# A change to a kernel

A Trainium2 kernel in raw Bass for eight cores. Each change is traced through the code before it is run; then its result is given, and at the end why.

## The inputs

From the reference program:

~~~python
D_MODEL = 1024
BATCH = 1
SEQ = 2048
DEPTH = 1
N_META = 16
GRID_W = 64
D_ATTN = D_MODEL // 2
N_HEADS = 8
N_KV_HEADS = 2
HEAD_DIM = D_ATTN // N_HEADS
KV_GROUP = N_HEADS // N_KV_HEADS
D_KV = N_KV_HEADS * HEAD_DIM
ROPE_AXIS_PAIRS = HEAD_DIM // 4
ROPE_THETA = 10000.0
Q_BLOCK = 128
D_POOL = D_MODEL // 2
POOL_WINDOWS = (2, 4, 8, 16)
N_POOL_GROUPS = len(POOL_WINDOWS)
POOL_GROUP = D_POOL // N_POOL_GROUPS
D_MIX = D_ATTN + D_POOL
D_IN = D_ATTN + 2 * D_KV + D_POOL
D_FF = -(-8 * D_MODEL // (3 * 256)) * 256
EPS = 1e-6
kernel_name = "hybrid_gqa_axialrope_multiscale_pool_swiglu"
_drawn_inputs = setup_inputs
def setup_inputs(seed: int = 0) -> dict:
    key = jax.random.key(seed)
    ks = jax.random.split(key, 14)
    f32 = jnp.float32
    def gain(k, shape):
        return 1.0 + 0.05 * jax.random.normal(k, shape, f32)
    return {
        "x": jax.random.normal(ks[0], (BATCH, SEQ, D_MODEL), f32),
        "meta_tokens": jax.random.normal(ks[1], (N_META, D_MODEL), f32),
        "norm_mix": gain(ks[2], (DEPTH, D_MODEL)),
        "w_in": jax.random.normal(ks[3], (DEPTH, D_MODEL, D_IN), f32) * D_MODEL ** -0.5,
        "q_norm": gain(ks[4], (DEPTH, HEAD_DIM)),
        "k_norm": gain(ks[5], (DEPTH, HEAD_DIM)),
        "attn_out_norm": gain(ks[6], (DEPTH, D_ATTN)),
        "w_pool": jax.random.normal(ks[7], (DEPTH, N_POOL_GROUPS, POOL_GROUP, POOL_GROUP), f32) * POOL_GROUP ** -0.5,
        "pool_scale": gain(ks[8], (DEPTH, D_POOL)),
        "w_out": jax.random.normal(ks[9], (DEPTH, D_MIX, D_MODEL), f32) * D_MIX ** -0.5,
        "norm_ffn": gain(ks[10], (DEPTH, D_MODEL)),
        "w_ffn_in": jax.random.normal(ks[11], (DEPTH, D_MODEL, 2 * D_FF), f32) * D_MODEL ** -0.5,
        "w_ffn_down": jax.random.normal(ks[12], (DEPTH, D_FF, D_MODEL), f32) * D_FF ** -0.5,
        "norm_final": gain(ks[13], (D_MODEL,)),
    }
def setup_inputs(seed=0):
    import zlib
    import numpy as np
    out = dict(_drawn_inputs(seed))
    spreads = {}
    factors = {}
    for name, (base, spread) in spreads.items():
        noise = np.random.default_rng([zlib.crc32(name.encode()), seed]).standard_normal(out[name].shape)
        drawn = base * np.exp(spread * noise) if base else spread * noise
        out[name] = __import__('jax').numpy.asarray(drawn.astype(out[name].dtype))
    for name, factor in factors.items():
        out[name] = (out[name] * factor).astype(out[name].dtype)
    return out
~~~

## The kernel

This version passes the check below. Parts that the changes do not touch are left out, as marked.

~~~python
from contextlib import ExitStack
import numpy as np
import concourse.bass as bass
import concourse.mybir as mybir
F32 = mybir.dt.float32
F32R = mybir.dt.float32r
ACT = mybir.ActivationFunctionType
ALU = mybir.AluOpType
AX = mybir.AxisListType
CORES = 8
P = 128
D = 1024
SEQ = 2048
META = 16
GRID_W = 64
HEADS, KV, HD = 8, 2, 64
HG = HEADS // KV
DA = HEADS * HD
DKV = KV * HD
DP = 512
GROUPS = 4
WINDOWS = (2, 4, 8, 16)
DFF = 2816
EPS = 1e-6
ROPE_THETA = 10000.0
L = META + SEQ
KT = D // P
OWN = SEQ // CORES
HALO = max(WINDOWS) // 2
EXT = META + 2 * HALO
XO = OWN + EXT
UW = OWN + 2 * HALO
CT = OWN // P
REST = CORES - 1
NT = SEQ // P
NKT = NT + 1
PAIRS = CORES + 1
FT = DFF // P
W_TILES = KT + 3 * FT
ROUNDED = 4
RAW = 8
def split_hi(act, hi, src, scale=1.0):
    return act.activation(hi, src, ACT.Copy, scale=scale)
def matmul3(pe, out, st_hi, st_lo, mv_hi, mv_lo, start, stop):
    pe.matmul(out, st_hi, mv_hi, start=start, stop=False)
    pe.matmul(out, st_hi, mv_lo, start=False, stop=False)
    return pe.matmul(out, st_lo, mv_hi, start=False, stop=stop)
class Shared:
    pass
def project(nc, m, a):
    with ExitStack() as ctx:
        sb = lambda n, s, d=F32: ctx.enter_context(nc.sbuf_tensor(n, s, d))
        sem = lambda n: ctx.enter_context(nc.semaphore(n))
        ident, ones, eps, ps = m.ident, m.ones, m.eps, m.ps
        X_RING, T_RING, W_RAW, W_RING, X_PAIRS = ROUNDED, 4, 8, 4, 4
        OWN_PARTS, PART = 4, KT // 4
# ... lines 57 to 107 left out
        NORMS, KTURN, U = 2, 3, 4
        NORMS_AT = KT // 2 + 1
        ORDER = (0, CORES, *range(1, CORES))
        TILES = (0, 1, NT, *range(CT, NT))
        FIRST = 2
        def tiles(i):
            return (0, 1) if i == 0 else (NT,) if i == 1 else (CT * (i - 1), CT * (i - 1) + 1)
        def tiles_until(i):
            return sum(len(tiles(j)) for j in range(i + 1))
        def width(t):
            return P if t < NT else EXT
        def rows(i):
            return META if i == 1 else P
        def keys(i):
            p = ORDER[i]
            return slice(p * OWN, p * OWN + (META if i == 1 else OWN))
        def own(t):
            return t < CT or t == NT
        def columns(t):
            c0 = t * P if t < CT else OWN
            return slice(c0, c0 + width(t))
        def x_pair(t):
            return t // CT - 1
        def raw_tile(t):
            return x_raw[:, slot_of(x_pair(t)), :, t % CT * P:(t % CT + 1) * P]
        def slot_of(c):
            return (c + 2) % X_PAIRS
        def hi_lo(t):
            if own(t):
                return xo_hi[:, :, columns(t)], xo_lo[:, :, columns(t)]
            return x_hi[:, (t - CT) % X_RING], x_lo[:, (t - CT) % X_RING]
        def part(x, i):
            return x[:, i * PART:(i + 1) * PART, :]
        block = ctx.enter_context(nc.Block(no_gpsimd_drain=True))
        @block.sync
        def _(sp):
            half = KT // 2
            def load_w(w):
                if w >= W_RAW:
                    sp.wait_ge(w_lo_done, w - W_RAW + 1)
                sp.dma_start(w_raw[:, w % W_RAW, :], a["w_qu"][w]).then_inc(w_in[w % W_RAW], 16)
            def load_tokens(n):
                t, r = TILES[n], width(TILES[n])
                if n >= T_RING:
                    sp.wait_ge(ss_done, n - T_RING + 1)
                sp.dma_start(x_tok[0:r, n % T_RING, :], a["x_tok"][t * P:t * P + r]).then_inc(tok_in[n % T_RING], 16)
            def load_x(c):
                if c in (2, 3):
                    sp.wait_ge(w_lo_done, (3 if c == 2 else 4) * W_RAW // 2)
                elif c >= X_PAIRS:
                    sp.wait_ge(x_lo_even, c - X_PAIRS + 1)
                    sp.wait_ge(x_lo_odd, c - X_PAIRS + 1)
                sp.dma_start(x_raw[:, slot_of(c)], a["x_rest"][c]).then_inc(x_in[slot_of(c)], 16)
            sp.dma_start(g_in[:], a["norm_mix"]).then_inc(g_in_in, 16)
            for i in range(OWN_PARTS):
                sp.dma_start(part(m.x_own, i), part(a["x_own"], i)).then_inc(own_in[i], 16)
                for w in range(PART * i, PART * (i + 1)):
                    load_w(w)
            sp.dma_start(ident[:], a["ident"]).then_inc(const_in, 16)
            for i, g in enumerate(("q_norm", "k_norm")):
                sp.dma_start(g_qk[:, i, :], a[g].unsqueeze(0).broadcast_to([P, HD])).then_inc(const_in, 16)
            load_tokens(0)
            load_tokens(1)
            sp.dma_start(rope[:, 0:CT], a["rope"][:, 0:CT]).then_inc(rope_in[0], 16)
            load_tokens(2)
            for w in range(KT, KT + 4):
                load_w(w)
            for h in range(2):
                sp.dma_start(wkv_raw[:, h * half:(h + 1) * half, :], a["w_kv"][:, h * half:(h + 1) * half, :]).then_inc(wkv_in[h], 16)
            for w in range(KT + 4, 2 * KT):
                load_w(w)
            load_x(0)
            load_tokens(3)
            load_x(1)
            sp.dma_start(rope[:, CT:], a["rope"][:, CT:]).then_inc(rope_in[1], 16)
            load_tokens(4)
            for c in range(2, REST):
                load_x(c)
                load_tokens(2 * c + 1)
                load_tokens(2 * c + 2)
            for n in range(2 * REST + 1, NKT):
                load_tokens(n)
        @block.scalar
        def _(act):
            def split_own(i):
                act.wait_ge(own_in[i], 16)
                split_hi(act, part(xo_hi, i), part(m.x_own, i)).then_inc(xo_hi_done, 1)
            def split_w(w):
                act.wait_ge(w_in[w % W_RAW], 16 * (w // W_RAW + 1))
                if w >= W_RING:
                    act.wait_ge(w_used, w - W_RING + 1)
                split_hi(act, w_hi[w % W_RING], w_raw[:, w % W_RAW, :], g_in[:, w % KT:w % KT + 1]).then_inc(w_hi_done, 1)
            def split_kv(k):
                act.wait_ge(wkv_in[2 * k // KT], 16)
                split_hi(act, wkv_hi[:, k, :], wkv_raw[:, k, :], g_in[:, k:k + 1]).then_inc(wkv_hi_done, 1)
            def split(t):
                c = x_pair(t)
                act.wait_ge(x_in[slot_of(c)], 16 * (c // X_PAIRS + 1))
                if t - X_RING >= CT:
                    act.wait_ge(kv_done, TILES.index(t - X_RING) + 1)
                split_hi(act, hi_lo(t)[0], raw_tile(t)).then_inc(x_hi_done, 1)
            def square(n):
                r, x = width(TILES[n]), x_tok[:, n % T_RING, :]
                act.wait_ge(tok_in[n % T_RING], 16 * (n // T_RING + 1))
                act.activation(x[0:r], x[0:r], ACT.Square, accum_out=ss[0:r, n:n + 1]).then_inc(ss_done, 1)
            def deviations(i):
                n0, n1, r = tiles_until(i) - len(tiles(i)), tiles_until(i), width(tiles(i)[0])
                act.wait_ge(ss_done, n1)
                act.activation(sd[0:r, n0:n1], ss[0:r, n0:n1], ACT.Sqrt, scale=1.0 / D, bias=eps[0:r]).then_inc(sd_done, 1)
            def evacuate(i):
                r = rows(i)
# ... lines 219 to 229 left out
            def head_norm(i):
                n = KV * len(tiles(i))
                act.wait_ge(ssh_done, i + 1)
                act.activation(sdh[0:rows(i), 0:n], ssh[0:rows(i), 0:n], ACT.Sqrt, scale=1.0 / HD,
                               bias=eps[0:rows(i)]).then_inc(head_sd, 1)
            def key_hi(i):
                w = keys(i).stop - keys(i).start
                act.wait_ge(kt_done, i + 1)
                split_hi(act, m.k_st[0:HD, :, keys(i)],
                         ps[0:HD, KTURN, :].rearrange("p (g n) -> p g n", g=KV)[:, :, 0:w]).then_inc(k_hi_done, 1)
            def query_copy():
                act.wait_ge(w_used, KT)
                act.wait_ge(rs_done, 1)
                for j in range(CT):
                    act.activation(q_sb[:, j], ps[:, j, :], ACT.Copy, scale=rs[:, j:j + 1]).then_inc(q_copied, 1)
            def query_norm(j):
                act.wait_ge(q_ssh_done, j + 1)
                act.activation(sdq[:], ssq[:], ACT.Sqrt, scale=1.0 / HD, bias=eps[:]).then_inc(q_head_sd, 1)
            act.wait_ge(m.consts_set, 2)
            act.activation(sd[:, 0:1], eps[:], ACT.Copy)
# ... lines 250 to 277 left out
            act.wait_ge(rsb_done, 1)
            act.copy(rs_b[:], ps[:, NORMS, 0:XO]).then_inc(rsb_copied, 1)
            query_norm(0)
            split(CT + 1)
# ... lines 282 to 304 left out
        def _(dve):
            steps = [0]
            def link(ins):
                steps[0] += 1
                ins.then_inc(dve_step, 1)
                dve.wait_ge(dve_step, steps[0])
            def split_own(i):
                dve.wait_ge(xo_hi_done, i + 1)
                dve.tensor_tensor(part(xo_lo, i), part(m.x_own, i), part(xo_hi, i).bitcast(F32), ALU.subtract).then_inc(xo_lo_done, 1)
            def split_w(w):
                dve.wait_ge(w_hi_done, w + 1)
                dve.scalar_tensor_tensor(w_lo[w % W_RING], w_raw[:, w % W_RAW, :], g_in[:, w % KT:w % KT + 1],
                                         w_hi[w % W_RING].bitcast(F32), ALU.mult, ALU.subtract).then_inc(w_lo_done, 1)
            def split_kv(k):
                dve.wait_ge(wkv_hi_done, k + 1)
                dve.scalar_tensor_tensor(wkv_lo[:, k, :], wkv_raw[:, k, :], g_in[:, k:k + 1], wkv_hi[:, k, :].bitcast(F32),
                                         ALU.mult, ALU.subtract).then_inc(wkv_lo_done, 1)
            def split(t):
                dve.wait_ge(x_hi_done, t - CT + 1)
                hi, lo = hi_lo(t)
                dve.tensor_tensor(lo, raw_tile(t), hi.bitcast(F32), ALU.subtract).then_inc(x_lo_even, 1)
            def norms(i):
                n0, n1, r = tiles_until(i) - len(tiles(i)), tiles_until(i), width(tiles(i)[0])
                dve.wait_ge(sd_done, i + 1)
                dve.reciprocal(rs[0:r, n0:n1], sd[0:r, n0:n1]).then_inc(rs_done, 1)
            def rotate(out, other, src, table, r, n, heads):
                half = HD // 2
# ... lines 332 to 340 left out
            def key_sums(i):
                n, r = len(tiles(i)), rows(i)
                dve.wait_ge(k_sq_done, i + 1)
                dve.tensor_reduce(ssh[0:r, 0:n * KV], k_sq[0:r, 0:n, :].rearrange("p t (g n) -> p (t g) n", g=KV),
                                  AX.X, ALU.add).then_inc(ssh_done, 1)
            def key_post(i):
# ... lines 347 to 358 left out
                dve.tensor_tensor(k_tok[0:r, i % 2, 0:n].rearrange("p t g n -> p (t g) n"),
                                  t1[0:r, 0:n * DKV].rearrange("p (h n) -> p h n", n=HD),
                                  rsh[0:r, 0:n * KV].unsqueeze(2).broadcast_to([r, n * KV, HD]), ALU.mult).then_inc(k_post, 1)
            def key_lo(i):
                w = keys(i).stop - keys(i).start
                dve.wait_ge(k_hi_done, i + 1)
                dve.tensor_tensor(m.k_st[HD:P, :, keys(i)], ps[0:HD, KTURN, :].rearrange("p (g n) -> p g n", g=KV)[:, :, 0:w],
                                  m.k_st[0:HD, :, keys(i)].bitcast(F32), ALU.subtract).then_inc(k_lo_done, 1)
            def query_rotate(j):
# ... lines 368 to 375 left out
                dve.wait_ge(q_head_sd, j + 1)
                dve.reciprocal(rsq[:], sdq[:]).then_inc(q_turn_done, 1)
            def pool_input():
                dve.wait_ge(rsb_copied, 1)
                dve.wait_ge(w_used, 2 * KT)
                before, after = OWN + META, OWN + META + HALO
                for u0, c0, n in ((0, before, HALO), (HALO, 0, OWN), (HALO + OWN, after, HALO)):
                    dve.tensor_tensor(m.u_sb[:, :, u0:u0 + n], ps[:, U:U + GROUPS, c0:c0 + n],
                                      rs_b[:, c0:c0 + n].unsqueeze(1).broadcast_to([P, GROUPS, n]), ALU.mult).then_inc(m.u_ready, 1)
            q_other = m.u_sb[:].rearrange("p g n -> p (g n)")[:, 0:DA]
            dve.memset(eps[:], EPS).then_inc(m.consts_set, 1)
            dve.memset(ones[:], 1.0).then_inc(m.consts_set, 1)
            dve.memset(m.v_hi[:, :, :, HD:].bitcast(F32), 1.0).then_inc(m.v_ones_set, 1)
            dve.wait_ge(g_in_in, 16)
# ... lines 390 to 429 left out
        def _(pool):
            def split(t):
                pool.wait_ge(x_hi_done, t - CT + 1)
                hi, lo = hi_lo(t)
                pool.tensor_tensor(lo, raw_tile(t), hi.bitcast(F32), ALU.subtract).then_inc(x_lo_odd, 1)
            def key_gain(i):
# ... lines 436 to 439 left out
                k = kv_sb[0:r, i % 2, 0, 0:n]
                pool.tensor_tensor(k_sq[0:r, 0:n, :], k, k, ALU.mult).then_inc(k_sq_done, 1)
                pool.wait_ge(k_sq_done, i + 1)
                k4 = k.rearrange("p t (g n) -> p t g n", g=KV)
                g = g_qk[0:r, 1, :].unsqueeze(1).unsqueeze(1).broadcast_to([r, n, KV, HD])
                pool.tensor_tensor(k4, k4, g, ALU.mult).then_inc(k_gain_done, 1)
            def values(i):
                n, r = len(tiles(i)), rows(i)
                at = slice(tiles(i)[0], tiles(i)[0] + n)
                v = kv_sb[0:r, i % 2, 1, 0:n].rearrange("p t (g n) -> p g t n", g=KV)
                if i == 0:
                    pool.wait_ge(m.v_ones_set, 1)
                pool.tensor_copy(m.v_hi[0:r, :, at, 0:HD], v).then_inc(v_hi_done, 1)
                pool.wait_ge(v_hi_done, i + 1)
                pool.tensor_tensor(m.v_lo[0:r, :, at], v, m.v_hi[0:r, :, at, 0:HD].bitcast(F32), ALU.subtract).then_inc(v_lo_done, 1)
            def query_gain(j):
                pool.wait_ge(q_copied, j + 1)
                if j:
                    pool.wait_ge(q_ssh_done, j)
                pool.tensor_tensor(q_sq[:], q_sb[:, j], q_sb[:, j], ALU.mult).then_inc(q_sq_done, 1)
                pool.wait_ge(q_sq_done, j + 1)
                q = q_sb[:, j].rearrange("p (h n) -> p h n", n=HD)
                pool.tensor_tensor(q, q, g_qk[:, 0, :].unsqueeze(1).broadcast_to([P, HEADS, HD]), ALU.mult).then_inc(q_gain_done, 1)
            def query_out(j):
                pool.wait_ge(q_turn_done, j + 1)
# ... lines 465 to 474 left out
            for n, t in enumerate((0, 1, NT)):
                r = width(t)
                pool.tensor_scalar(rs_diag[0:r, columns(t)], ident[0:r, 0:r], rs[0:r, n:n + 1], None, ALU.mult).then_inc(diag_done, 1)
            query_gain(0)
            split(CT + 1)
# ... lines 480 to 491 left out
        def _(pe):
            def queries(k):
                pe.wait_ge(w_lo_done, k + 1)
                if k % PART == 0:
                    pe.wait_ge(xo_lo_done, k // PART + 1)
                for j in range(CT):
                    t = slice(j * P, (j + 1) * P)
                    last = matmul3(pe, ps[:, j, :], xo_hi[:, k, t], xo_lo[:, k, t], w_hi[k % W_RING], w_lo[k % W_RING],
                                   k == 0, k == KT - 1)
                last.then_inc(w_used, 1)
            def pool_input(k):
                w = KT + k
                pe.wait_ge(w_lo_done, w + 1)
                for f in range(GROUPS):
                    c = slice(f * P, (f + 1) * P)
                    last = matmul3(pe, ps[:, U + f, 0:XO], w_hi[w % W_RING][:, c], w_lo[w % W_RING][:, c],
                                   xo_hi[:, k, :], xo_lo[:, k, :], k == 0, k == KT - 1)
                last.then_inc(w_used, 1)
# ... lines 510 to 537 left out
            for k in range(KT):
                pool_input(k)
                if k == NORMS_AT:
                    pe.wait_ge(diag_done, 3)
                    for t in (0, 1, NT):
                        r = width(t)
                        last = pe.matmul(ps[:, NORMS, columns(t)], ones[0:r, :], rs_diag[0:r, columns(t)], start=True, stop=True)
                    last.then_inc(rsb_done, 1)
            for i in range(PAIRS):
                for j in range(len(tiles(i))):
                    keys_values(i, j)
                if i >= 2:
                    turn_keys(i - 2)
            turn_keys(PAIRS - 2)
            turn_keys(PAIRS - 1)
def attend_and_feed(nc, m, a):
    W = HG * P
    ROW = 2 * HD
    HALF = SEQ // 2
    CHUNKS = 2 * HG
    SCALE = HD ** -0.5
    RING, P_RING = 9, 7
    LAG = 5
    CHUNK_AT = (1, 3, 4, 6, 7, 9, 10, 12)
    OUT_AT, TAIL_AT, Q2_AT = 7, 8, 15
    POOL_FROM = 8
    FIRST_AT = 10
    MAP_AT, Y_COPY_AT, Y_HI_AT, Y_SQ_AT = 1, 2, (4, 5, 6, 7), (4, 7, 10)
    STEPS = CT * KV
    VALUES, MISC = m.VALUES, 7
    HI = 4
    OUT_PAIRS = KT // 2
    POOL_OUT = (0, 1, 2)
    TILE_AT = {t: w for w, t in enumerate(stream_order())}
    X2_SUMS, OUT_SUMS, UP, WIDE = 3, 2, 2, 4
    MIX_SUMS = 7
    UP_X2 = X2_SUMS - UP
    SUMS_AT = 1
    ATTENTION, POOLING = 0, 1
    POOL_CUTS = (3, 4)
    LAST = GROUPS // 2
    with ExitStack() as ctx:
        sem = lambda n: ctx.enter_context(nc.semaphore(n))
        ident, ps, q_raw, eps, ones = m.ident, m.ps, m.q_raw, m.eps, m.ones
        with ExitStack() as attention:
            sb = lambda n, s, d=F32: attention.enter_context(nc.sbuf_tensor(n, s, d))
            probs = sb("probs", [P, P_RING, W])
            p_hi = sb("p_hi", [P, RING, W], F32R)
            p_lo = sb("p_lo", [P, RING, W], F32R)
            k_one = sb("k_one", [HD + 1, KV, L], F32R)
            q_hi = sb("q_hi", [P, KV, W], F32R)
            q_lo = sb("q_lo", [HD + 1, KV, W], F32R)
            window_sums = [sb(f"window_sums{j}", [P, UW]) for j in range(2)]
# ... lines 591 to 598 left out
        with ExitStack() as feeding:
            sb = lambda n, s, d=F32: feeding.enter_context(nc.sbuf_tensor(n, s, d))
            mix_hi = sb("mix_hi", [P, GROUPS, OWN], F32R)
            mix_lo = sb("mix_lo", [P, GROUPS, OWN], F32R)
            sq_mix = sb("sq_mix", [P, GROUPS, OWN])
            rs_mix = sb("rs_mix", [P, 2, OWN])
            x2 = sb("x2", [P, KT, OWN])
            h_hi = sb("h_hi", [P, KT, OWN], F32R)
            h_lo = sb("h_lo", [P, KT, OWN], F32R)
            sq_x2 = sb("sq_x2", [P, 2, 2 * OWN])
            o_scaled = sb("o_scaled", [P, GROUPS, OWN])
            sum_x2 = sb("sum_x2", [P, 2 * OWN])
            rs2 = sb("rs2", [P, OWN])
            gate = sb("gate", [P, 2, OWN])
            silu = sb("silu", [P, 2, OWN])
            gu = sb("gu", [P, 2, OWN])
            gu_hi = sb("gu_hi", [P, 3, OWN], F32R)
            gu_lo = sb("gu_lo", [P, 3, OWN], F32R)
            sq_x3 = sb("sq_x3", [P, KT, OWN])
            rs3 = sb("rs3", [P, OWN])
            root = sb("root", [P, 1])
            y_out = sb("y_out", [P, KT, OWN])
        g_mix, g_ffn, g_final = m.g_mix, m.g_ffn, m.g_final
        v_one, v_low = m.v_hi[:, 0].rearrange("p t n -> p (t n)"), m.v_lo[:, 0].rearrange("p t n -> p (t n)")
        w_hi = [m.rounded[:, 3, :], m.k_st[:, 0, 0:D], v_one[:, 0:D], v_low[:, 0:D]]
        w_lo = [m.rounded[:, 2, :], m.k_st[:, 0, D:2 * D], v_one[:, D:2 * D], m.w_over_u[:, 0:D]]
        const_in, windows, pooled = sem("a_const_in"), sem("a_windows"), sem("a_pooled")
        y_done, y_copied, y_hi_done, y_lo_done = sem("a_y_done"), sem("a_y_copied"), sem("a_y_hi_done"), sem("a_y_lo_done")
        sq_y_done, y_summed = sem("a_sq_y_done"), sem("a_y_summed")
        k_copied, ones_set = sem("a_k_copied"), sem("a_ones_set")
        q_turned, q_hi_done, q_lo_done = sem("a_q_turned"), sem("a_q_hi_done"), sem("a_q_lo_done")
        q_max_turned = sem("a_q_max_turned")
        chunk_done, chunk_max = sem("a_chunk_done"), sem("a_chunk_max")
        tail_done, tail_max = sem("a_tail_done"), sem("a_tail_max")
        max_done, neg_max_done = sem("a_max_done"), sem("a_neg_max_done")
        scored, exp_done, hi_done, lo_done = sem("a_scored"), sem("a_exp_done"), sem("a_hi_done"), sem("a_lo_done")
        pool_lo_done = sem("a_pool_lo_done")
        valued, oT_done, rden_done, o_done = sem("a_valued"), sem("a_oT_done"), sem("a_rden_done"), sem("a_o_done")
        w_hi_done, w_lo_done, w_used, pool_cut = sem("f_w_hi_done"), sem("f_w_lo_done"), sem("f_w_used"), sem("f_pool_cut")
        last_rden, last_o = sem("f_last_rden"), sem("f_last_o")
        mix_hi_done, mix_lo_done = sem("f_mix_hi_done"), sem("f_mix_lo_done")
        sq_mix_done, ss_mix_done = sem("f_sq_mix_done"), sem("f_ss_mix_done")
        sd_mix_done, rs_mix_done = sem("f_sd_mix_done"), sem("f_rs_mix_done")
        base_scaled, base_done = sem("f_base_scaled"), sem("f_base_done")
        o_scaled_done, x2_done, sq2_done, sum2_done = (sem("f_o_scaled"), sem("f_x2_done"), sem("f_sq2_done"), sem("f_sum2_done"))
        ss2_done, sd2_done, rs2_done = sem("f_ss2_done"), sem("f_sd2_done"), sem("f_rs2_done")
        h_hi_done, h_lo_done = sem("f_h_hi_done"), sem("f_h_lo_done")
        gate_done, scaled_done = sem("f_gate_done"), sem("f_scaled_done")
        silu_done, gu_done, gu_hi_done, gu_lo_done = sem("f_silu_done"), sem("f_gu_done"), sem("f_gu_hi_done"), sem("f_gu_lo_done")
        down_done, x3_done, sq3_done, ss3_done = sem("f_down_done"), sem("f_x3_done"), sem("f_sq3_done"), sem("f_ss3_done")
        sd3_done, rs3_done, y_out_done, out_store = sem("f_sd3_done"), sem("f_rs3_done"), sem("f_y_out_done"), sem("f_out_store")
        out_scaled, y_out_pool = sem("f_out_scaled"), sem("f_y_out_pool")
        def rows(kt):
            return P if kt < NT else META
        def on_pool(n):
            return n >= POOL_FROM and n % 2 == 0
        def lows(n):
            pool = sum(on_pool(i) for i in range(n + 1))
            return n + 1 - pool, pool
        def wait_low(eng, n):
            if on_pool(n):
                eng.wait_ge(pool_lo_done, lows(n)[1])
            else:
                eng.wait_ge(lo_done, lows(n)[0])
        def low(subtract, eng, s, kt):
            n, r = NKT * s + kt, rows(kt)
            eng.wait_ge(hi_done, n + 1)
            subtract(p_lo[0:r, n % RING, :], probs[0:r, n % P_RING, :], p_hi[0:r, n % RING, :].bitcast(F32),
                     ALU.subtract).then_inc(pool_lo_done if on_pool(n) else lo_done, 1)
        def wait_cut(eng, w):
            if w in POOL_CUTS:
                eng.wait_ge(pool_cut, POOL_CUTS.index(w) + 1)
            else:
                eng.wait_ge(w_lo_done, w + 1 - sum(c < w for c in POOL_CUTS))
        def tokens(h):
            return slice(h * P, (h + 1) * P)
        def pair(b):
            return slice(2 * b, 2 * b + 2)
        def flat(x, b):
            return x[:, pair(b), :].rearrange("p k n -> p (k n)")
        block = ctx.enter_context(nc.Block(no_gpsimd_drain=True))
        @block.sync
        def _(sp):
            def load_w(w):
                if w < 2 * OUT_PAIRS:
                    half = POOLING if w < OUT_PAIRS else ATTENTION
                    src = a["w_stream"][pair(w % OUT_PAIRS), :, half * DP:(half + 1) * DP].rearrange("d p n -> p d n")
                    dst = m.w_raw[:, w % RAW, :].rearrange("p (d n) -> p d n", d=2)
                else:
                    src, dst = a["w_stream"][w], m.w_raw[:, w % RAW, :]
                sp.dma_start(dst, src).then_inc(m.w_in[w % RAW], 16)
            sp.dma_start(corr[:], a["corr"]).then_inc(const_in, 16)
            sp.dma_start(wp_raw[:], a["w_pool"].rearrange("g p n -> p g n")).then_inc(const_in, 16)
            for dst, src in ((m.g_mix, "mix_norm"), (m.g_ffn, "norm_ffn"), (m.g_final, "norm_final")):
                sp.dma_start(dst[:], a[src]).then_inc(m.gains_in, 16)
            for w in range(RAW):
                load_w(w)
            for w in range(RAW, W_TILES):
                wait_cut(sp, w - RAW)
                load_w(w)
            by_dve = [k for k in range(KT) if k not in POOL_OUT]
            for i, k in enumerate(by_dve):
                if i % 2 == 0 and i + 1 < len(by_dve):
                    continue
                first = by_dve[i - 1] if i % 2 else k
                sp.wait_ge(y_out_done, i + 1)
                sp.dma_start(a["out"][:, first:k + 1, :], y_out[:, first:k + 1, :]).then_inc(out_store, 16)
            for i, k in enumerate(POOL_OUT):
                sp.wait_ge(y_out_pool, len(POOL_OUT) + i + 1)
                sp.dma_start(a["out"][:, k:k + 1, :], y_out[:, k:k + 1, :]).then_inc(out_store, 16)
            sp.wait_ge(out_store, 16 * (len(by_dve) // 2 + len(by_dve) % 2 + len(POOL_OUT)))
        @block.gpsimd
        def _(pool):
            pool.memset(k_one[HD:HD + 1].bitcast(F32), 1.0).then_inc(ones_set, 1)
            pool.wait_ge(ones_set, 1)
            pooling_windows(pool, m, window_sums, corr, wp_raw, const_in, windows)
            pool.sem_inc(pooled, 1)
            for s in range(STEPS):
                for kt in range(NKT):
                    if on_pool(NKT * s + kt):
                        low(pool.tensor_tensor, pool, s, kt)
                    if s == STEPS - 1 and kt in Y_SQ_AT:
                        i = Y_SQ_AT.index(kt)
                        if i == 0:
                            pool.wait_ge(y_copied, 1)
                            pool.tensor_tensor(sq_y[:], y_sb[:], y_sb[:], ALU.mult).then_inc(sq_y_done, 1)
                        else:
                            pool.wait_ge(sq_y_done, i)
                            n = GROUPS >> i
                            pool.tensor_tensor(sq_y[:, 0:n], sq_y[:, 0:n], sq_y[:, n:2 * n], ALU.add).then_inc(sq_y_done, 1)
            for w in POOL_CUTS:
                pool.wait_ge(w_hi_done, w + 1)
                pool.tensor_tensor(w_lo[w % HI], m.w_raw[:, w % RAW, :], w_hi[w % HI].bitcast(F32), ALU.subtract).then_inc(pool_cut, 1)
            for b in range(OUT_PAIRS):
                pool.wait_ge(base_scaled, b + 1)
                pool.tensor_tensor(x2[:, pair(b), :], x2[:, pair(b), :], m.x_own[:, pair(b), 0:OWN], ALU.add).then_inc(base_done, 1)
            pool.wait_ge(sq2_done, 2)
            pool.tensor_tensor(sum_x2[:], sq_x2[:, 0, :], sq_x2[:, 1, :], ALU.add).then_inc(sum2_done, 1)
            pool.wait_ge(sq2_done, 3)
            pool.wait_ge(sum2_done, 1)
            pool.tensor_tensor(sum_x2[:], sum_x2[:], sq_x2[:, 0, :], ALU.add).then_inc(sum2_done, 1)
            pool.wait_ge(rs2_done, 1)
            for f in range(FT):
                pool.wait_ge(silu_done, f + 1)
                pool.tensor_tensor(silu[:, f % 2, :], silu[:, f % 2, :], rs2[:], ALU.mult).then_inc(scaled_done, 1)
            pool.wait_ge(out_scaled, len(POOL_OUT))
            for h in range(CT):
                pool.wait_ge(rs3_done, h + 1)
                for k in POOL_OUT:
                    pool.tensor_tensor(y_out[:, k, tokens(h)], y_out[:, k, tokens(h)], rs3[:, tokens(h)], ALU.mult).then_inc(y_out_pool, 1)
        @block.tensor
        def _(pe):
            def turn_q(x, g):
                if x > 0:
                    pe.wait_ge(q_lo_done, x)
                for h in range(HG):
                    last = pe.transpose(ps[:, MISC, h * P:(h + 1) * P], q_raw[:, x, h, 0:ROW], ident[:])
                last.then_inc(q_turned, 1)
            def score_chunk(x, g, c):
                h, half = c // 2, c % 2
                if c == 0:
                    pe.wait_ge(q_hi_done, x + 1)
                if c >= 2 or x > 0:
                    pe.wait_ge(chunk_max, CHUNKS * x + c - 1)
                for b in range(2):
                    k0 = HALF * half + 512 * b
                    last = pe.matmul(ps[:, 2 * half + b, :], q_hi[:, g, h * P:(h + 1) * P],
                                     m.k_st[:, g, k0:k0 + 512], start=True, stop=True)
                last.then_inc(chunk_done, 1)
            def score_tail(x, g):
                for h in range(HG):
                    last = pe.matmul(ps[:, MISC, h * META:(h + 1) * META], q_hi[:, g, h * P:(h + 1) * P],
                                     m.k_st[:, g, SEQ:L], start=True, stop=True)
                last.then_inc(tail_done, 1)
            def turn_max(x, g):
                pe.wait_ge(neg_max_done, x + 1)
                for h in range(HG):
                    last = pe.transpose(ps[0:HD + 1, MISC, h * P:(h + 1) * P], q_raw[:, x, h, HD:ROW + 1], ident[:])
                last.then_inc(q_max_turned, 1)
            def score(s, g, kt):
# ... lines 779 to 786 left out
                pe.matmul(ps[0:r, bank, :], m.k_st[:, g, keys], q_hi[:, g, :], start=True, stop=False)
                pe.matmul(ps[0:r, bank, :], k_one[:, g, keys], q_lo[:, g, :], start=False, stop=True).then_inc(scored, 1)
            def values(s, g, kt):
                r = rows(kt)
# ... lines 791 to 797 left out
            def pooling_map():
                pe.wait_ge(chunk_max, CHUNKS * STEPS)
                pe.wait_ge(pooled, 1)
                for g in range(GROUPS):
                    last = matmul3(pe, ps[:, g // 2, (g % 2) * OWN:(g % 2 + 1) * OWN], m.wp_hi[:, g, :], m.wp_lo[:, g, :],
                                   m.d_hi[:, g, :], m.d_lo[:, g, :], True, True)
                last.then_inc(y_done, 1)
            def pooling_sums():
                pe.wait_ge(sq_y_done, len(Y_SQ_AT))
                pe.matmul(ps[:, MIX_SUMS, POOLING * OWN:(POOLING + 1) * OWN], ones[:], sq_y[:, 0, :], start=True,
                          stop=True).then_inc(y_summed, 1)
            def step(s):
                g, og, prepare = s % KV, 1 - s % KV, s + 1 < STEPS
# ... lines 811 to 843 left out
            def mixer_sums():
                pe.wait_ge(sq_mix_done, 3)
                for k in range(GROUPS):
                    last = pe.matmul(ps[:, MIX_SUMS, ATTENTION * OWN:(ATTENTION + 1) * OWN], ones[:], sq_mix[:, k, :],
                                     start=k == 0, stop=k == GROUPS - 1)
                last.then_inc(ss_mix_done, 1)
# ... lines 850 to 897 left out
                values(STEPS - 1, (STEPS - 1) % KV, kt)
            pe.wait_ge(y_lo_done, GROUPS)
            for b in range(OUT_PAIRS):
                out_half(b, POOLING)
                if b == SUMS_AT:
                    mixer_sums()
            pe.wait_ge(oT_done, STEPS)
            pe.wait_ge(sd_mix_done, 2)
            for b in range(OUT_PAIRS):
                out_half(b, ATTENTION)
            for f in range(FT):
                gate_up(f)
                if f:
                    down(f - 1)
            down(FT - 1)
            for k in range(KT):
                if k % 2 == 0:
                    pe.wait_ge(sq3_done, k // 2 + 1)
                last = pe.matmul(ps[:, OUT_SUMS, 0:OWN], ones[:], sq_x3[:, k, :], start=k == 0, stop=k == KT - 1)
            last.then_inc(ss3_done, 1)
        @block.scalar
        def _(act):
            def q_high(x, g):
                act.wait_ge(q_turned, x + 1)
                split_hi(act, q_hi[:, g, :], ps[:, MISC, :]).then_inc(q_hi_done, 1)
            def exp(s, g, kt):
                n, r = NKT * s + kt, rows(kt)
                act.wait_ge(scored, n + 1)
                if n >= P_RING:
                    wait_low(act, n - P_RING)
                act.activation(probs[0:r, n % P_RING, :], ps[0:r, 4 + (g + kt) % 2, :], ACT.Exp,
                               scale=SCALE).then_inc(exp_done, 1)
            def high(s, kt):
                n, r = NKT * s + kt, rows(kt)
                act.wait_ge(exp_done, n + 1)
                if n >= RING:
                    act.wait_ge(valued, n - RING + 1)
                split_hi(act, p_hi[0:r, n % RING, :], probs[0:r, n % P_RING, :]).then_inc(hi_done, 1)
            def output(s):
                act.wait_ge(valued, NKT * (s + 1))
                if s:
                    act.wait_ge(o_done, s)
                act.copy(oT[:], ps[:, VALUES, :]).then_inc(oT_done, 1)
            def y_high(k):
                act.wait_ge(y_copied, 1)
                act.wait_ge(m.gains_in, 16 * 3)
                split_hi(act, m.y_hi[:, k, :], y_sb[:, k, :], g_mix[:, GROUPS + k:GROUPS + k + 1]).then_inc(y_hi_done, 1)
            def split_w(w):
                if w >= W_TILES:
                    return
                act.wait_ge(m.w_in[w % RAW], 16 * (w // RAW + 1))
                if w >= HI:
                    act.wait_ge(w_used, w - HI + 1)
                split_hi(act, w_hi[w % HI], m.w_raw[:, w % RAW, :]).then_inc(w_hi_done, 1)
# ... lines 952 to 966 left out
            def mix_high(k):
                act.wait_ge(o_scaled_done, k // 2 + 1)
                split_hi(act, mix_hi[:, k, :], o_scaled[:, k, :], g_mix[:, k:k + 1]).then_inc(mix_hi_done, 1)
            def mix_square(k, t):
                act.activation(sq_mix[:, k, t], m.o_sb[:, k, t], ACT.Square).then_inc(sq_mix_done, 1)
            def mixer_norm(i):
                act.wait_ge(ss_mix_done if i == ATTENTION else y_summed, 1)
                act.activation(rs_mix[:, i, :], ps[:, MIX_SUMS, i * OWN:(i + 1) * OWN], ACT.Sqrt, scale=1.0 / DA,
                               bias=eps[:]).then_inc(sd_mix_done, 1)
            def x2_high(d):
                split_hi(act, h_hi[:, d, :], x2[:, d, :], g_ffn[:, d:d + 1]).then_inc(h_hi_done, 1)
            def square_x2(b):
                if b >= 2:
                    act.wait_ge(sum2_done, 1)
                act.activation(sq_x2[:, b % 2, :], flat(x2, b), ACT.Square).then_inc(sq2_done, 1)
            q_high(0, 0)
            for g in range(KV):
                act.copy(k_one[0:HD, g, :], m.k_st[0:HD, g, :].bitcast(F32)).then_inc(k_copied, 1)
            for s in range(STEPS):
                step(s)
# ... lines 987 to 1007 left out
            act.wait_ge(ss2_done, 1)
            act.activation(rs2[:], ps[:, X2_SUMS, 0:OWN], ACT.Sqrt, scale=1.0 / D, bias=eps[:]).then_inc(sd2_done, 1)
            for f in range(FT):
                split_w(TILE_AT["gate", f] + HI)
                act.wait_ge(gate_done, f + 1)
                if f >= 2:
                    act.wait_ge(gu_done, f - 1)
                act.activation(silu[:, f % 2, :], gate[:, f % 2, :], ACT.Silu).then_inc(silu_done, 1)
                split_w(TILE_AT["up", f] + HI)
                act.wait_ge(gu_done, f + 1)
                if f >= 3:
                    act.wait_ge(w_used, TILE_AT["down", f - 3] + 1)
                split_hi(act, gu_hi[:, f % 3, :], gu[:, f % 2, :]).then_inc(gu_hi_done, 1)
                if f:
                    split_w(TILE_AT["down", f - 1] + HI)
            act.activation(root[:], eps[:], ACT.Sqrt)
            for b in range(OUT_PAIRS):
                act.wait_ge(x3_done, b + 1)
                act.activation(sq_x3[:, pair(b), :], x2[:, pair(b), :], ACT.Square).then_inc(sq3_done, 1)
                for k in POOL_OUT:
                    if k // 2 == b - 1:
                        act.activation(y_out[:, k, :], x2[:, k, :], ACT.Copy, scale=g_final[:, k:k + 1]).then_inc(out_scaled, 1)
            act.wait_ge(ss3_done, 1)
            for h in range(CT):
                act.activation(rs3[:, tokens(h)], ps[:, OUT_SUMS, tokens(h)], ACT.Sqrt, scale=1.0 / D, bias=eps[:]).then_inc(sd3_done, 1)
        @block.vector
        def _(dve):
            def chunk_maximum(x, g, c):
                h, half = c // 2, c % 2
                dve.wait_ge(chunk_done, CHUNKS * x + c + 1)
                dve.tensor_reduce(mx[:, g, h, half:half + 1], ps[:, 2 * half:2 * half + 2, :].rearrange("p b n -> p (b n)"),
                                  AX.X, ALU.max).then_inc(chunk_max, 1)
            def tail_maximum(x, g):
                dve.wait_ge(tail_done, x + 1)
                dve.tensor_reduce(mx[:, g, :, 2], ps[:, MISC, 0:HG * META].rearrange("p (h n) -> p h n", n=META),
                                  AX.X, ALU.max).then_inc(tail_max, 1)
            def maximum(x, g):
                dve.wait_ge(chunk_max, CHUNKS * (x + 1))
                dve.wait_ge(tail_max, x + 1)
                dve.tensor_reduce(mx_all[:], mx[:, g], AX.X, ALU.max).then_inc(max_done, 1)
                dve.wait_ge(max_done, x + 1)
                dve.tensor_tensor(q_raw[:, x, :, ROW], q_raw[:, x, :, 0], mx_all[:], ALU.subtract).then_inc(neg_max_done, 1)
            def q_low(x, g):
                dve.wait_ge(q_max_turned, x + 1)
                dve.tensor_tensor(q_lo[:, g, :], ps[0:HD + 1, MISC, :], q_hi[0:HD + 1, g, :].bitcast(F32),
                                  ALU.subtract).then_inc(q_lo_done, 1)
            def normalise(s):
                qt, g = s // KV, s % KV
                dve.wait_ge(oT_done, s + 1)
                dve.reciprocal(rden[:], oT[HD:P, :]).then_inc(rden_done, 1)
                dve.wait_ge(rden_done, s + 1)
                for odd in range(2):
                    pairs = lambda x: x.rearrange("p (h o n) -> p h o n", o=2, n=P)[:, :, odd, :]
                    last = dve.tensor_tensor(m.o_sb[odd * HD:(odd + 1) * HD, 2 * g:2 * g + 2, qt * P:(qt + 1) * P],
                                             pairs(oT[0:HD, :]), pairs(rden[:]), ALU.mult)
                last.then_inc(o_done, 1)
            def normalise_last(j):
                two = slice(j * OWN, (j + 1) * OWN)
                if j == 0:
                    dve.wait_ge(oT_done, STEPS)
                dve.reciprocal(rden[:, two], oT[HD:P, two]).then_inc(last_rden, 1)
                dve.wait_ge(last_rden, j + 1)
                for odd in range(2):
# ... lines 1071 to 1074 left out
            def y_low(k):
                dve.wait_ge(y_hi_done, k + 1)
                dve.scalar_tensor_tensor(m.y_lo[:, k, :], y_sb[:, k, :], g_mix[:, GROUPS + k:GROUPS + k + 1],
                                         m.y_hi[:, k, :].bitcast(F32), ALU.mult, ALU.subtract).then_inc(y_lo_done, 1)
            def split_w(w):
                if w >= W_TILES or w in POOL_CUTS:
                    return
                dve.wait_ge(w_hi_done, w + 1)
                dve.tensor_tensor(w_lo[w % HI], m.w_raw[:, w % RAW, :], w_hi[w % HI].bitcast(F32), ALU.subtract).then_inc(w_lo_done, 1)
            def scale_heads(j):
                by = rs_mix[:, ATTENTION, :].unsqueeze(1).broadcast_to([P, 2, OWN])
                dve.tensor_tensor(o_scaled[:, pair(j), :], m.o_sb[:, pair(j), :], by, ALU.mult).then_inc(o_scaled_done, 1)
            def mix_low(k):
                dve.wait_ge(mix_hi_done, k + 1)
                dve.scalar_tensor_tensor(mix_lo[:, k, :], o_scaled[:, k, :], g_mix[:, k:k + 1], mix_hi[:, k, :].bitcast(F32),
                                         ALU.mult, ALU.subtract).then_inc(mix_lo_done, 1)
            def mixer_reciprocal(i):
                n = 1 if i == POOLING else 2
                dve.wait_ge(sd_mix_done, n)
                dve.reciprocal(rs_mix[:, i, :], rs_mix[:, i, :]).then_inc(rs_mix_done, 1)
                dve.wait_ge(rs_mix_done, n)
            def base(b):
                by = rs_mix[:, POOLING, :].unsqueeze(1).broadcast_to([P, 2, OWN])
                dve.wait_ge(w_used, b + 1)
                dve.tensor_tensor(x2[:, pair(b), :], ps[:, b, :].rearrange("p (j n) -> p j n", j=2), by, ALU.mult).then_inc(base_scaled, 1)
            def x2_low(d):
                dve.wait_ge(h_hi_done, d + 1)
                dve.scalar_tensor_tensor(h_lo[:, d, :], x2[:, d, :], g_ffn[:, d:d + 1], h_hi[:, d, :].bitcast(F32),
                                         ALU.mult, ALU.subtract).then_inc(h_lo_done, 1)
            def step(s):
                og, prepare = 1 - s % KV, s + 1 < STEPS
# ... lines 1106 to 1150 left out
            for b in range(OUT_PAIRS):
                dve.wait_ge(w_used, OUT_PAIRS + b + 1)
                dve.wait_ge(base_done, b + 1)
                dve.tensor_tensor(flat(x2, b), ps[:, WIDE + b, :], flat(x2, b), ALU.add).then_inc(x2_done, 1)
                if b:
                    x2_low(2 * b - 2)
# ... lines 1157 to 1162 left out
            dve.wait_ge(sd2_done, 1)
            dve.reciprocal(rs2[:], rs2[:]).then_inc(rs2_done, 1)
            dve.wait_ge(rs2_done, 1)
            for f in range(FT):
                dve.wait_ge(w_used, TILE_AT["gate", f] + 1)
                dve.tensor_tensor(gate[:, f % 2, :], ps[:, f % 2, 0:OWN], rs2[:], ALU.mult).then_inc(gate_done, 1)
                split_w(TILE_AT["gate", f] + HI)
                dve.wait_ge(scaled_done, f + 1)
                dve.wait_ge(w_used, TILE_AT["up", f] + 1)
                if f >= 2:
                    dve.wait_ge(gu_lo_done, f - 1)
                dve.tensor_tensor(gu[:, f % 2, :], silu[:, f % 2, :], ps[:, UP + f % 2, 0:OWN], ALU.mult).then_inc(gu_done, 1)
                split_w(TILE_AT["up", f] + HI)
                dve.wait_ge(gu_hi_done, f + 1)
                dve.tensor_tensor(gu_lo[:, f % 3, :], gu[:, f % 2, :], gu_hi[:, f % 3, :].bitcast(F32),
                                  ALU.subtract).then_inc(gu_lo_done, 1)
                if f:
                    split_w(TILE_AT["down", f - 1] + HI)
            for b in range(OUT_PAIRS):
                dve.wait_ge(down_done, b + 1)
                dve.tensor_tensor(flat(x2, b), ps[:, WIDE + b, :], flat(x2, b), ALU.add).then_inc(x3_done, 1)
            for h in range(CT):
                dve.wait_ge(sd3_done, h + 1)
                dve.reciprocal(rs3[:, tokens(h)], rs3[:, tokens(h)]).then_inc(rs3_done, 1)
            dve.wait_ge(rs3_done, CT)
            for k in range(KT):
                if k not in POOL_OUT:
                    dve.scalar_tensor_tensor(y_out[:, k, :], x2[:, k, :], g_final[:, k:k + 1], rs3[:], ALU.mult,
                                             ALU.mult).then_inc(y_out_done, 1)
def pooling_windows(pool, m, sums, corr, wp_raw, const_in, chain):
    u = m.u_sb
    n = [0]
    def link(ins):
        n[0] += 1
        ins.then_inc(chain, 1)
        pool.wait_ge(chain, n[0])
    pool.wait_ge(const_in, 32)
    a0, b0 = HALO, HALO + OWN
    for g, w in enumerate(WINDOWS):
        src, have = u[:, g, :], 1
        reach = w // 2
        while have < w:
            have *= 2
            h = have // 2
            ahead = reach - have // 2
            lo, hi = a0 - ahead, b0 + ahead
            dst = sums[(have.bit_length() + g) % 2]
            before, behind = (1, 0) if have == 2 else (h // 2, h // 2)
            link(pool.tensor_tensor(dst[:, lo:hi], src[:, lo - before:hi - before], src[:, lo + behind:hi + behind], ALU.add))
            src = dst
        link(pool.tensor_scalar(src[:, a0:b0], src[:, a0:b0], 1.0 / w, 1.0, ALU.mult, ALU.mult))
        link(pool.tensor_tensor(src[:, b0 - HALO:b0], src[:, b0 - HALO:b0], corr[:, g, :], ALU.mult))
        link(pool.tensor_tensor(u[:, g, a0:b0], src[:, a0:b0], u[:, g, a0:b0], ALU.subtract))
    link(pool.tensor_copy(m.d_hi, u[:, :, a0:b0]))
    link(pool.tensor_tensor(m.d_lo, u[:, :, a0:b0], m.d_hi.bitcast(F32), ALU.subtract))
    link(pool.tensor_copy(m.wp_hi, wp_raw[:]))
    link(pool.tensor_tensor(m.wp_lo, wp_raw[:], m.wp_hi.bitcast(F32), ALU.subtract))
def stream_order():
    order = [("out", d) for d in range(KT)]
    for f in range(FT + 1):
        if f < FT:
            order += [("gate", f), ("up", f)]
        if f:
            order.append(("down", f - 1))
    return order
def build(nc, a):
    m = Shared()
    with ExitStack() as ctx:
        sb = lambda n, s, d=F32: ctx.enter_context(nc.sbuf_tensor(n, s, d))
        sem = lambda n: ctx.enter_context(nc.semaphore(n))
        m.ident, m.ones, m.eps = sb("ident", [P, P]), sb("ones", [P, P]), sb("eps", [P, 1])
        m.ps = ctx.enter_context(nc.psum_tensor("ps", [P, 8, 512], F32))
        m.VALUES = 6
        m.g_mix, m.g_ffn, m.g_final = sb("g_mix", [P, KT]), sb("g_ffn", [P, KT]), sb("g_final", [P, KT])
# ... lines 1237 to 1246 left out
        with ExitStack() as kv:
            kvb = lambda n, s, d=F32: kv.enter_context(nc.sbuf_tensor(n, s, d))
# ... lines 1249 to 1252 left out
            with ExitStack() as early:
                m.u_sb = early.enter_context(nc.sbuf_tensor("u_sb", [P, GROUPS, UW], F32))
# ... lines 1255 to 1282 left out
def kernel(x, meta_tokens, norm_mix, w_in, q_norm, k_norm, attn_out_norm, w_pool, pool_scale, w_out,
# ... lines 1284 to 1306 left out
    for core in range(CORES):
# ... lines 1308 to 1314 left out
    a = {k[3:]: nc.dram_tensor(k, v.shape, mybir.dt.from_np(v.dtype), kind="ExternalInput").ap() for k, v in in_maps[0].items()}
    a["out"] = nc.dram_tensor("out_x", (P, KT, OWN), F32, kind="ExternalOutput").ap()
# ... lines 1317 to 1321 left out
~~~

## The check

Each version is built for the chip and then run in the instruction-level simulator with its race detector on. The run must end, and the outputs must be finite and agree with the reference within bounds. A version can fail by a data race, a semaphore race, a deadlock, NaN or inf, wrong values, a read of memory that it has not written, or a refusal by the build. The simulator fills memory that was never written with NaN and refuses most reads of bytes that still belong to an earlier tile.

## Change 1, to the kernel above

~~~diff
--- before.py
+++ after.py
@@ -567,9 +567,9 @@
     VALUES, MISC = m.VALUES, 7
     HI = 4
     OUT_PAIRS = KT // 2
-    POOL_OUT = (0, 1, 2)
+    POOL_OUT = (0, 1)
     TILE_AT = {t: w for w, t in enumerate(stream_order())}
-    X2_SUMS, OUT_SUMS, UP, WIDE = 3, 2, 2, 4
+    X2_SUMS, OUT_SUMS, OUT_NORMS, UP, WIDE = 3, 2, 0, 2, 4
     MIX_SUMS = 7
     UP_X2 = X2_SUMS - UP
     SUMS_AT = 1
@@ -615,7 +615,9 @@
             gu_hi = sb("gu_hi", [P, 3, OWN], F32R)
             gu_lo = sb("gu_lo", [P, 3, OWN], F32R)
             sq_x3 = sb("sq_x3", [P, KT, OWN])
-            rs3 = sb("rs3", [P, OWN])
+            rs3 = sb("rs3", [P, CT])
+            rs3_diag = sb("rs3_diag", [P, OWN])
+            rs3_b = sb("rs3_b", [P, OWN])
             root = sb("root", [P, 1])
             y_out = sb("y_out", [P, KT, OWN])
         g_mix, g_ffn, g_final = m.g_mix, m.g_ffn, m.g_final
@@ -648,6 +650,7 @@
         down_done, x3_done, sq3_done, ss3_done = sem("f_down_done"), sem("f_x3_done"), sem("f_sq3_done"), sem("f_ss3_done")
         sd3_done, rs3_done, y_out_done, out_store = sem("f_sd3_done"), sem("f_rs3_done"), sem("f_y_out_done"), sem("f_out_store")
         out_scaled, y_out_pool = sem("f_out_scaled"), sem("f_y_out_pool")
+        diag3_done, rsb3_done, rsb3_copied = sem("f_diag3_done"), sem("f_rsb3_done"), sem("f_rsb3_copied")
         def rows(kt):
             return P if kt < NT else META
         def on_pool(n):
@@ -704,7 +707,7 @@
                 sp.wait_ge(y_out_done, i + 1)
                 sp.dma_start(a["out"][:, first:k + 1, :], y_out[:, first:k + 1, :]).then_inc(out_store, 16)
             for i, k in enumerate(POOL_OUT):
-                sp.wait_ge(y_out_pool, len(POOL_OUT) + i + 1)
+                sp.wait_ge(y_out_pool, i + 1)
                 sp.dma_start(a["out"][:, k:k + 1, :], y_out[:, k:k + 1, :]).then_inc(out_store, 16)
             sp.wait_ge(out_store, 16 * (len(by_dve) // 2 + len(by_dve) % 2 + len(POOL_OUT)))
         @block.gpsimd
@@ -742,10 +745,9 @@
                 pool.wait_ge(silu_done, f + 1)
                 pool.tensor_tensor(silu[:, f % 2, :], silu[:, f % 2, :], rs2[:], ALU.mult).then_inc(scaled_done, 1)
             pool.wait_ge(out_scaled, len(POOL_OUT))
-            for h in range(CT):
-                pool.wait_ge(rs3_done, h + 1)
-                for k in POOL_OUT:
-                    pool.tensor_tensor(y_out[:, k, tokens(h)], y_out[:, k, tokens(h)], rs3[:, tokens(h)], ALU.mult).then_inc(y_out_pool, 1)
+            pool.wait_ge(rsb3_copied, 1)
+            for k in POOL_OUT:
+                pool.tensor_tensor(y_out[:, k, :], y_out[:, k, :], rs3_b[:], ALU.mult).then_inc(y_out_pool, 1)
         @block.tensor
         def _(pe):
             def turn_q(x, g):
@@ -913,8 +915,13 @@
             for k in range(KT):
                 if k % 2 == 0:
                     pe.wait_ge(sq3_done, k // 2 + 1)
-                last = pe.matmul(ps[:, OUT_SUMS, 0:OWN], ones[:], sq_x3[:, k, :], start=k == 0, stop=k == KT - 1)
+                for h in range(CT):
+                    last = pe.matmul(ps[:, OUT_SUMS + h, 0:1], sq_x3[:, k, tokens(h)], ones[:, 0:1], start=k == 0, stop=k == KT - 1)
             last.then_inc(ss3_done, 1)
+            for h in range(CT):
+                pe.wait_ge(diag3_done, h + 1)
+                pe.matmul(ps[:, OUT_NORMS, tokens(h)], ones[:], rs3_diag[:, tokens(h)], start=True, stop=True).then_inc(rsb3_done, 1)
+            pe.matmul(ps[:, OUT_NORMS + 1, 0:OWN], ones[:], rs3_diag[:], start=True, stop=True).then_inc(rsb3_done, 1)
         @block.scalar
         def _(act):
             def q_high(x, g):
@@ -1028,8 +1035,9 @@
                     if k // 2 == b - 1:
                         act.activation(y_out[:, k, :], x2[:, k, :], ACT.Copy, scale=g_final[:, k:k + 1]).then_inc(out_scaled, 1)
             act.wait_ge(ss3_done, 1)
-            for h in range(CT):
-                act.activation(rs3[:, tokens(h)], ps[:, OUT_SUMS, tokens(h)], ACT.Sqrt, scale=1.0 / D, bias=eps[:]).then_inc(sd3_done, 1)
+            act.activation(rs3[:], ps[:, OUT_SUMS:OUT_SUMS + CT, 0], ACT.Sqrt, scale=1.0 / D, bias=eps[:]).then_inc(sd3_done, 1)
+            act.wait_ge(rsb3_done, CT + 1)
+            act.copy(rs3_b[:], ps[:, OUT_NORMS + 1, 0:OWN]).then_inc(rsb3_copied, 1)
         @block.vector
         def _(dve):
             def chunk_maximum(x, g, c):
@@ -1181,13 +1189,15 @@
             for b in range(OUT_PAIRS):
                 dve.wait_ge(down_done, b + 1)
                 dve.tensor_tensor(flat(x2, b), ps[:, WIDE + b, :], flat(x2, b), ALU.add).then_inc(x3_done, 1)
+            dve.wait_ge(sd3_done, 1)
+            dve.reciprocal(rs3[:], rs3[:]).then_inc(rs3_done, 1)
+            dve.wait_ge(rs3_done, 1)
             for h in range(CT):
-                dve.wait_ge(sd3_done, h + 1)
-                dve.reciprocal(rs3[:, tokens(h)], rs3[:, tokens(h)]).then_inc(rs3_done, 1)
-            dve.wait_ge(rs3_done, CT)
+                dve.tensor_scalar(rs3_diag[:, tokens(h)], ident[:], rs3[:, h:h + 1], None, ALU.mult).then_inc(diag3_done, 1)
+            dve.wait_ge(rsb3_done, CT)
             for k in range(KT):
                 if k not in POOL_OUT:
-                    dve.scalar_tensor_tensor(y_out[:, k, :], x2[:, k, :], g_final[:, k:k + 1], rs3[:], ALU.mult,
+                    dve.scalar_tensor_tensor(y_out[:, k, :], x2[:, k, :], g_final[:, k:k + 1], ps[:, OUT_NORMS, 0:OWN], ALU.mult,
                                              ALU.mult).then_inc(y_out_done, 1)
 def pooling_windows(pool, m, sums, corr, wp_raw, const_in, chain):
     u = m.u_sb
~~~

### Trace

1. Hunks in order.
   - Constants: `POOL_OUT` becomes (0, 1), and `OUT_NORMS` = 0 is new.
   - SBUF: `rs3` goes from [P, 256] to [P, 2]; `rs3_diag` and `rs3_b`, both [P, 256], are new.
   - Semaphores: `diag3_done`, `rsb3_done` and `rsb3_copied` are new.
   - SP: the stores of the Pool tiles wait for `i + 1`.
   - Pool: one multiply per tile, by `rs3_b`, after `rsb3_copied`.
   - PE: sums as [P, 1] columns in banks 2 and 3, then broadcasts into banks 0 and 1.
   - ACT: one Sqrt over two columns, then a copy of bank 1 into `rs3_b`.
   - DVE: reciprocal of [P, 2], two diagonals, and a final multiply that reads bank 0.

2. `POOL_OUT` counts.
   - ACT has `if k // 2 == b - 1`. For k = 0 and 1 this holds at b = 1, so `out_scaled` reaches 2, and Pool waits for `len(POOL_OUT)` = 2.
   - SP gets `by_dve` = [2..7]. i = 0 continues; i = 1 stores 2:4 after `y_out_done` 2; i = 3 stores 4:6 after 4; i = 5 stores 6:8 after 6. DVE makes exactly six increments.
   - The Pool stores wait for 1 and 2, and Pool now makes one increment per whole tile, k = 0 then k = 1. The old offset existed because two halves were multiplied.
   - The final wait is 16 * (3 + 0 + 2) = 80, matching five stores. The counts agree.

3. Sums on PE. `pe.matmul(ps[:, OUT_SUMS + h, 0:1], sq_x3[:, k, tokens(h)], ones[:, 0:1], ...)`.
   - The stationary operand is [128, 128], the moving one [128, 1], the output [128, 1]. Output row m is the sum over p of sq_x3[p, k, 128h + m], that is, token 128h + m on partition m.
   - k = 0 starts and k = 7 stops each group.
   - Do the interleaved groups clear each other? The Trainium skill's PSUM page says a starting matmul clears the written bits of one 2 KiB bank only. h = 0 is in bank 2 and h = 1 in bank 3, so both groups survive. All operands are fp32 in SBUF.

4. Is bank 3, newly written here, still being read?
   - Its last readers printed are `gu` reads at `UP + f % 2`; f = 21 uses bank 3 and f = 20 bank 2.
   - PE begins after `sq3_done` 1, which ACT gives after `x3_done` 1, which DVE gives after its whole `f` loop.
   - In that loop DVE also waits `gu_hi_done` f + 1, which ACT gives after `gu_done`, so the f = 21 read has completed. Bank 3's earlier use as `X2_SUMS` lies before `ss2_done`. The remaining x3 additions use `WIDE + b`, banks 4 to 7, away from banks 2 and 3.

5. ACT Sqrt. It reads `ps[:, OUT_SUMS:OUT_SUMS + CT, 0]`, shape [128, 2] with an element step of 512 inside the partition, and writes `rs3` [128, 2].
   - `ss3_done` is on the last matmul, k = 7 with h = 1. The TensorE page states that matmuls finish in program order, so bank 2 is complete too.
   - PE's next instruction waits for `diag3_done`, which depends on this Sqrt, so nothing writes those banks meanwhile.

6. DVE chain. `sd3_done` 1 has one increment. The in-place reciprocal increments `rs3_done`, and `dve.wait_ge(rs3_done, 1)` stands before the pointer-scalar reads `rs3[:, h:h + 1]`; the needed same-engine wait is present.
   - h = 0 writes `rs3_diag` columns 0:128 and h = 1 writes 128:256, each as ident times a [P, 1] scalar. All 256 columns are written.
   - The operand form matches Pool's `rs_diag` instruction: scalar, `None`, `ALU.mult`.

7. Broadcasts. For h = 0, PE waits `diag3_done` 1 and writes bank 0 columns 0:128; for h = 1 it waits 2 and writes 128:256. The third matmul reads the whole diagonal, after 2, into bank 1 columns 0:256. `rsb3_done` goes 1, 2, 3.
   - Does the second `start=True` in bank 0 spoil the first half? Only bits are cleared, the data stays, and nothing is accumulated afterwards.
   - Each result is ones.T @ diag: every partition gets rs3 of token n in column n. The zeros of `ident` add nothing to the finite reciprocals.
   - Earlier users of banks 0 and 1, the `gate` reads, precede the diagonals in the DVE queue, and `diag3_done` carries that order, with DVE's completion of those reads shown already through `gate_done` and ACT's Silu.

8. Does PE collide with the readers? DVE waits `rsb3_done` 2 = CT, so both halves of bank 0 are done in PE order; the third matmul, possibly in flight, writes bank 1. ACT waits 3 and reads bank 1. DVE in bank 0 and ACT in bank 1 run side by side in different banks, which the PSUM page allows. The separate copy of the row in bank 1 closes this suspicion.

9. Final multiplies. The DVE instruction has `x2` in SBUF, one PSUM tensor `ps[:, OUT_NORMS, 0:OWN]`, and an SBUF pointer scalar: only one PSUM tensor, both shapes [128, 256]. Pool reads `y_out` and `rs3_b`, both in SBUF, so it never touches PSUM. `rsb3_copied` covers all of `rs3_b`, and `out_scaled` covers the tiles. g_final was waited for through `gains_in`, and no new reader of it appears.

10. Space and overlays. Net growth is 8 - 1024 + 2048 = 1032 bytes. The feeding tensors come to about 80,912 bytes. The attention set they overlay has 78,080 printed, plus `oT`, `rden`, `y_sb`, `sq_y`, `wp_raw` and others in left-out lines, which exceed the remaining 2.8 KB if shaped as their uses need (`oT` and `rden`: 2048 each).
   - Bytes that shift: `rs3_diag`, `rs3_b`, `root` and `y_out` land on late attention tensors such as `q_hi`, `q_lo` and the window sums. Their first writes come at the kernel's tail, after the FFN loop, where PE, DVE, ACT and Pool have all exchanged waits that descend from attention's end. `root` is written by ACT after the f = 21 split. No live attention data remains.

11. Is there a cycle? PE sums → ACT Sqrt → DVE diagonals → PE broadcasts → DVE, ACT → Pool → SP. ACT waits for `rsb3_done` 3 after issuing Sqrt, and DVE waits for 2 after issuing the diagonals. No wait points backwards. Each new semaphore has a single incrementing engine. The removed waits for `rs3_done` on Pool go with the reads of `rs3` they guarded.

12. Weighing. No fault was followed to a failure. The riskiest new access is the DVE read of bank 0 while PE may still be writing; `dve.wait_ge(rsb3_done, CT)` together with the third matmul's `OUT_NORMS + 1` closes it. What remains is the unseen allocation total and a builder's view of a one-column matmul, for which the Trainium skill states no prohibition. The forecast is a pass.

Verdict before the run: it passes the check (chance of passing: 91 in 100).

### Result

The version passed the check. It also gave the right result on a Trainium2 chip.

## Why change 1 passed

A near version failed with a data race:

~~~text
PsumBankConflict: PSUM bank conflict (core 0): Activation READ(ps) and the earlier DVE READ(ps) both use PSUM bank 0, partitions 0-31, and nothing orders them: the earlier instruction is DVE instruction #405 and engine Activation is only synchronized with DVE instructions through #399.
[cut]
~~~

From that version to this one:

~~~diff
--- before.py
+++ after.py
@@ -922,4 +922,5 @@
                 pe.wait_ge(diag3_done, h + 1)
                 pe.matmul(ps[:, OUT_NORMS, tokens(h)], ones[:], rs3_diag[:, tokens(h)], start=True, stop=True).then_inc(rsb3_done, 1)
+            pe.matmul(ps[:, OUT_NORMS + 1, 0:OWN], ones[:], rs3_diag[:], start=True, stop=True).then_inc(rsb3_done, 1)
         @block.scalar
         def _(act):
@@ -1036,6 +1037,6 @@
             act.wait_ge(ss3_done, 1)
             act.activation(rs3[:], ps[:, OUT_SUMS:OUT_SUMS + CT, 0], ACT.Sqrt, scale=1.0 / D, bias=eps[:]).then_inc(sd3_done, 1)
-            act.wait_ge(rsb3_done, CT)
-            act.copy(rs3_b[:], ps[:, OUT_NORMS, 0:OWN]).then_inc(rsb3_copied, 1)
+            act.wait_ge(rsb3_done, CT + 1)
+            act.copy(rs3_b[:], ps[:, OUT_NORMS + 1, 0:OWN]).then_inc(rsb3_copied, 1)
         @block.vector
         def _(dve):
~~~

The change gives the broadcast row of `rs3` two readers in PSUM: DVE takes it straight into the final multiply, and ACT copies it to `rs3_b` for Pool, which has no PSUM access. Both are released by PE's `rsb3_done`, and nothing orders one against the other. The easiest break is therefore two reads of one bank. The Trainium skill's PSUM page counts reads against reads, on one bank and 32-partition quadrant, as a collision.

What holds it is the third matmul into `OUT_NORMS + 1`, with `act.wait_ge(rsb3_done, CT + 1)` and the copy from that bank. DVE reads bank 0, ACT reads bank 1. DVE waits only for `CT`, so the third matmul may still run while DVE reads, but it writes bank 1.

In the near version the copy read `ps[:, OUT_NORMS, 0:OWN]` after `CT`. The message names exactly that: an ACT read and a DVE read (instruction #405) of bank 0, with ACT synchronised to DVE only through #399. Likely #399 is the second diagonal, whose `diag3_done` reaches ACT through PE, and #405 the last of six multiplies. The differing lines remove the shared bank and add no wait between the two readers.

The trace in hindsight. The forecast was right. Step 8 decided it: "DVE in bank 0 and ACT in bank 1 run side by side in different banks". One sentence of step 4 is false: it places bank 3's use as `X2_SUMS` before `ss2_done`, but ACT's Sqrt into `rs2` reads `ps[:, X2_SUMS, 0:OWN]` after `act.wait_ge(ss2_done, 1)`. The conclusion stands, because DVE waits for `sd2_done` before its `f` loop. Recounted: stores 3 + 2 give 80; net growth is 8 - 1024 + 2048 = 1032 bytes; the printed attention tensors total 78,080. Step 12 named PE against DVE as the riskiest pair; the near run shows ACT against DVE, which step 8 had closed. Step 10 leaned on left-out shapes for the overlay total; the pass settles that the version builds. The one-column matmul that step 12 left open is settled too, in the simulator and by the correct chip run.

To carry over. When one PSUM row gains readers on two engines, check whether anything orders those reads against each other; a shared producer semaphore does not, so they need different banks or 32-partition quadrants, or a wait between them.
